# A change to a kernel

A Trainium2 kernel in raw Bass. Each change is traced through the code before it is run; then its result is given, and at the end why.

## The inputs

From the reference program:

~~~python
D_MODEL = 1024
BATCH = 1
SEQ = 256
DEPTH = 1
HEAD_DIM = 64
BRANCH_WIDTH = D_MODEL // 2
N_BRANCHES = 4
N_HEADS = BRANCH_WIDTH // HEAD_DIM
SSM_HEADS = N_HEADS
SSM_GROUPS = 2
SSM_STATE = 128
SSM_CONV = 4
SSM_CHUNK = 256
SSM_BC = SSM_GROUPS * SSM_STATE
SSM_CONV_DIM = BRANCH_WIDTH + 2 * SSM_BC
MOBA_BLOCK = 256
MOBA_TOPK = 3
MOBA_Q_CHUNK = 64
FOX_Q_BLOCK = 128
SWA_WINDOW = 128
SWA_KV_HEADS = 2
REL_BUCKETS = 32
REL_MAX_EXACT = REL_BUCKETS // 2
REL_MAX_DISTANCE = 1024
N_BIAS_HEADS = 2 * N_HEADS
D_FF = 256 * math.ceil(8 * D_MODEL / 3 / 256)
NORM_EPS = 1e-6
SPLIT_SIZES = (
    BRANCH_WIDTH,
    SSM_CONV_DIM,
    SSM_HEADS,
    3 * BRANCH_WIDTH,
    3 * BRANCH_WIDTH,
    N_HEADS,
    BRANCH_WIDTH,
    2 * SWA_KV_HEADS * HEAD_DIM,
    N_BRANCHES * D_MODEL,
)
D_IN_PROJ = sum(SPLIT_SIZES)
SPLIT_POINTS = [int(v) for v in np.cumsum(SPLIT_SIZES)[:-1]]
D_CONV = 1024
CONV_WIDTH = 31
RWKV_HEAD = 64
RWKV_HEADS = D_MODEL // RWKV_HEAD
def setup_inputs(seed=0):
    out = dict(first_inputs(seed))
    for name, value in second_inputs(seed + 1).items():
        if name != "x":
            out[name + "_2"] = value
    return out
def setup_inputs(seed=0):
    import zlib
    import numpy as np
    out = dict(_drawn_inputs(seed))
    spreads = {}
    factors = {'conv_b': 4.322,
     'sinks': 4.054,
     'ada_b_2': 8.0,
     'conv_b_2': 8.0,
     'conv_ln_g_2': 6.812,
     'conv_ln_b_2': 64.0,
     'rwkv_w2_2': 8.0,
     'rwkv_a0_2': 8.0,
     'rwkv_k_k_2': 18.558,
     'rwkv_k_a_2': 6.25,
     'rwkv_gn_g_2': 4.464,
     'rwkv_gn_b_2': 59.559}
    for name, (base, spread) in spreads.items():
        noise = np.random.default_rng([zlib.crc32(name.encode()), seed]).standard_normal(out[name].shape)
        drawn = base * np.exp(spread * noise) if base else spread * noise
        out[name] = jnp.asarray(drawn.astype(out[name].dtype))
    for name, factor in factors.items():
        out[name] = (out[name] * factor).astype(out[name].dtype)
    return out
~~~

## The kernel

This version passes the check below. Parts that the changes do not touch are left out, as marked.

~~~python
import math
from contextlib import ExitStack
import numpy as np
import concourse.bass as bass
from concourse import mybir
F32 = mybir.dt.float32
ACT = mybir.ActivationFunctionType
ALU = mybir.AluOpType
AX = mybir.AxisListType
T = 256
D = 1024
P = 128
KT = D // P
TT = T // P
# ... lines 15 to 26 left out
R_PAIRS = D // P
# ... lines 28 to 97 left out
    def __init__(self, sem, by=1):
        self.sem, self.by, self.n, self.value = sem, by, 0, {}
    def step(self, name):
        self.n += self.by
        assert self.value.get(name, self.n) == self.n, name
        self.value[name] = self.n
        return self.sem, self.by
    def upto(self, name):
        return self.sem, self.value.get(name, 1)
# ... lines 107 to 110 left out
    scalar_tensor_tensor = tensor_reduce = tensor_tensor_reduce = reciprocal = memset = dma_start = nothing
    wait_ge = then_inc = nothing
def build(nc, a, out):
    with ExitStack() as ctx:
        def sb(name, *shape):
            return ctx.enter_context(nc.sbuf_tensor(name, list(shape), F32))
        def tally(name, by=1):
            return Tally(ctx.enter_context(nc.semaphore(name)), by)
        pe, act, dve, pool = (tally("steps_done_by_" + n) for n in ("pe", "act", "dve", "pool"))
        N_SLOTS = 12
        in_slot = [tally(f"loads_into_slot{n}", 16) for n in range(N_SLOTS)]
        in_last = [tally(f"loads_into_last_rows{n}", 16) for n in range(2)]
        in_x = [tally(f"loads_into_x{t}", 16) for t in range(TT)]
        in_ident, in_cst, in_par, in_row, in_relb, in_cst1, in_wdv, in_hk, in_cst2, in_lo2, in_cmask, in_acb, in_cm, in_g, in_gate, in_fg = (
            tally("loads_into_" + n, 16)
            for n in ("ident", "cst", "par", "row", "relb", "cst1", "wdv", "hk", "cst2", "lo2", "cmask", "acb", "cm", "g", "gate_bias", "final_g"))
        in_ada = [tally(f"loads_into_ada{n}", 16) for n in range(2)]
# ... lines 128 to 133 stand in the diff
        to_out = tally("stores_to_out", 16)
        cst = sb("cst", P, NKEPT)
        par = sb("par", P, NPCOL)
        row = sb("row", P, NRCOL)
        bank = [ctx.enter_context(nc.psum_tensor(f"bank{n}", [P, 512], F32)) for n in range(8)]
        slots = sb("slots", P, N_SLOTS, D)
        slot = [slots[:, n, :] for n in range(N_SLOTS)]
        hT = sb("hT", P, KT, T)
        x = sb("x", P, TT, D)
        adaA = sb("adaA", P, 3 * D)
        stat = sb("stat", P, 6)
        small = sb("small", P, 89)
        sums = sb("sums", P, 24)
        warm = sb("warm", P, 1)
        relb = sb("relb", REL_BUCKETS, 2 * NH)
        sc = sb("sc", P, KT)
        padA = sb("padA", P, 30 + T)
        conv = sb("conv", P, T)
        th = sb("th", P, T)
# ... lines 153 to 158 stand in the diff
        def PC(name, j=0, n=1):
            return par[:, PCOL[name] + j:PCOL[name] + j + n]
        def view3(ap, n):
            return ap.rearrange("p (a b) -> p a b", b=n)
        def half(n):
            return bank[n][:, 0:T]
        ident, flip, ones = C("ident"), C("flip"), C("ones")
        cT = PC("c", 0, KT)
        pad1 = padA[:, 0:CONV1 - 1 + T]
        quarter = [(t, h) for t in range(TT) for h in range(2)]
        ARENA = 30800
        arena = sb("arena", P, ARENA)
        used = [0]
        def carve(*shape, rows=P):
            n = int(np.prod(shape))
            v = arena[0:rows, used[0]:used[0] + n]
# ... lines 175 to 267 left out
        def down_rows(j):
            if j == DOWN - 1:
                return [(arena[:, 32 * T + h * D:32 * T + (h + 1) * D], in_last[h]) for h in range(2)]
# ... lines 271 to 291 left out
        lw, en, odd = (carve(T) for _ in range(3))
# ... lines 293 to 296 left out
        eT = carve(R_PAIRS * CHUNKS)
# ... lines 298 to 339 left out
        NR = 9
        R_, K_, V_, VAL, GATE, OGP, ROG, GCP, GRP = range(NR)
        LNSUM, LNVAR = NR, NR + 1
        LAST = R_PAIRS - 1
        PAIR_OF = {"o": (OGP, ROG), "g": (GCP, GRP), "v": (VAL, GATE)}
        vraw = view3(x[:, 1, 512:], P)
        SUMS = {"o": osum, "g": bs, "v": [x[:, 0, 0:512], x[:, 0, 512:], x[:, 1, 0:512]]}
        NEXT, OWN = (VAL, GATE, K_, R_, V_), (OGP, ROG, GCP, GRP)
        ORDER = [(w, 0) for w in NEXT]
        for pair in range(R_PAIRS):
            ORDER += [(w, pair + 1) for w in NEXT if pair < LAST] + [(w, pair) for w in OWN if pair < LAST]
        ORDER += [(w, LAST) for w in (OGP, ROG, LNSUM, GCP, LNVAR, GRP)]
        PLACE = {wq: n for n, wq in enumerate(ORDER)}
# ... lines 353 to 416 left out
        def pre_pair(e, n):
            one, two = pre_banks(n)
            s2, s3, s4 = pre_sums(n)
# ... lines 420 to 425 left out
            e.wait_ge(*dve.upto(f"pre.s2.{n}"))
            quarter_product(e, one[:, 2, :], s2, xt[1]).then_inc(*pe.step(f"pre.q126.{n}"))
            e.wait_ge(*dve.upto(f"pre.s4.{n}"))
            quarter_product(e, two[:, 0, :], odd[:, 0:512], xt[0])
            quarter_product(e, two[:, 1, :], s3, xt[2])
            quarter_product(e, two[:, 2, :], s4, high[:, :, tokens(1)])
# ... lines 432 to 435 left out
        def pe_pre(e):
            e.wait_ge(*pool.upto("padA.zero"))
            keep_busy(e, 12, 7)
            e.wait_ge(*in_ident.upto("ident"))
            pe_norm1(e)
            e.wait_ge(*in_wdv.upto("small"))
# ... lines 442 to 448 left out
            e.wait_ge(*in_relb.upto("relb"))
            e.wait_ge(*in_cst1.upto("cst1"))
# ... lines 451 to 455 left out
            e.wait_ge(*in_cst.upto("cst"))
# ... lines 457 to 474 left out
        def scores(e, b, i):
            q, k = qr[b], dk if b == "d" else ks[b]
            for t in range(TT):
                for hh, r in enumerate(HEAD_ROWS):
# ... lines 479 to 485 left out
        def weigh_two(e, i, one, two):
# ... lines 487 to 494 left out
            for t in range(TT):
                for hh, what in enumerate((one, two)):
# ... lines 497 to 503 left out
        def pe_heads(e, i):
            def gate_pair(n):
                even, odd = GATE_SLOTS[n]
                one, two = gate_banks(i)
                s2, s3, s4 = gate_sums(i, (n + 1) % 2)
# ... lines 509 to 517 left out
                quarter_product(e, one[:, 2, :], s2, xt[1]).then_inc(*pe.step(f"g126.{n}.{i}"))
# ... lines 519 to 524 left out
                quarter_product(e, two[:, 1, :], s3, xt[2])
                quarter_product(e, two[:, 2, :], s4, high[:, :, tokens(1)])
                quarter_product(e, two[:, 3, :], slot[odd][:, 512:], xt[3]).then_inc(*pe.step(f"g5734.{n}.{i}"))
            def slice_pair(b):
                even, odd = PAIR_SLOTS[b]
                one, two = pair_banks(b, i)
                s2, s3, s4 = pair_sums(b, i)
# ... lines 532 to 543 left out
                product(e, one[:, 2, :], s2, xt[1]).then_inc(*pe.step(f"q126.{b}.{i}"))
# ... lines 545 to 552 left out
                product(e, two[:, 1, :], s3, xt[2])
                product(e, two[:, 2, :], s4, high[:, :, tokens(1)])
# ... lines 555 to 617 left out
            if i == PAIRS - 1:
                e.wait_ge(*dve.upto("ya.sq"))
                sum_channels(e, half(4), sqs, W // P).then_inc(*pe.step("ya.sum"))
# ... lines 621 to 743 left out
        def pe_gate_up(e, n):
            g, u = raw_slots(n)
            one, two = (view3(bank[2 * (n % 2) + b][:, :], P) for b in range(2))
            s1, s2, s3, s4 = weight_sums(n)
# ... lines 748 to 758 left out
            quarter_product(e, one[:, 1, :], s2, t2).then_inc(*pe.step(f"p26.{n}"))
# ... lines 760 to 768 left out
            quarter_product(e, two[:, 1, :], s3, t3)
            e.wait_ge(*dve.upto(f"ws4.{n}"))
            quarter_product(e, two[:, 2, :], s4, high[:, :, tokens(1)])
# ... lines 772 to 817 left out
        def pe_norm34(e):
# ... lines 819 to 836 left out
            e.wait_ge(*act.upto("norm4.s3.0"))
            e.wait_ge(*dve.upto("norm4.s7.0"))
            low_rank_half(0)
            e.wait_ge(*in_slot[VAL].upto("rw%d.0" % VAL))
            half_project(e, proj(VAL, 0), slot[VAL], 0)
            e.wait_ge(*in_slot[GATE].upto("rw%d.0" % GATE))
            half_project(e, proj(GATE, 0), slot[GATE], 0)
            turn_tokens_of(e, "norm4", 6, 1)
            low_rank_half(1).then_inc(*pe.step("lora"))
            half_project(e, proj(VAL, 0), slot[VAL], 1).then_inc(*pe.step(f"p{VAL}.0"))
            half_project(e, proj(GATE, 0), slot[GATE], 1).then_inc(*pe.step(f"p{GATE}.0"))
# ... lines 848 to 866 left out
        def read_out(e, n):
            if n >= 0:
# ... lines 869 to 871 left out
                elif w in (VAL, GATE) and q > 1:
                    e.wait_ge(*dve.upto(f"vq11.{q}" if w == VAL else f"vq1221.{q}"))
                elif w in (OGP, ROG) and q < LAST:
                    e.wait_ge(*dve.upto(f"oq11.{q}" if w == OGP else f"oq1221.{q}"))
                elif w in (OGP, ROG, LNSUM, LNVAR):
                    e.wait_ge(*dve.upto({OGP: f"og.{q}", ROG: f"rg.{q}", LNSUM: "ln.mean", LNVAR: "ln.ms"}[w]))
                else:
                    name = {VAL: "hv", GATE: "cth", R_: "own.r", K_: "own.k", V_: "own.v", GCP: "gc", GRP: "gr"}[w]
                    e.wait_ge(*act.upto(f"{name}.{q}"))
        def projection(e, w, q):
            n = PLACE[w, q]
            e.wait_ge(*in_slot[w].upto(f"rw{w}.{q}"))
            read_out(e, n - 2)
            for k in range(KT):
                end = e.matmul(proj(w, q), slot[w][:, k * P:(k + 1) * P], hT[:, k, :], start=k == 0, stop=k == KT - 1)
                if k == KT - 1:
                    end.then_inc(*pe.step(f"p{w}.{q}"))
                yield
        def gate_banks_of(q):
            return [view3(bank[PLACE[w, q] % 2][:, :], P) for w in (GCP, GRP)]
        def output_banks_of(q):
            return [view3(bank[PLACE[w, q] % 2][:, :], P) for w in (OGP, ROG)]
        def value_banks_of(q):
            return [view3(bank[PLACE[w, q] % 2][:, :], P) for w in (VAL, GATE)]
        def own_pair(e, what, q):
            even, odd = PAIR_OF[what]
            one, two = {"g": gate_banks_of, "o": output_banks_of, "v": value_banks_of}[what](q)
# ... lines 899 to 904 stand in the diff
                if n == 0:
                    e.wait_ge(*in_slot[even].upto(f"rw{even}.{q}"))
# ... lines 907 to 920 stand in the diff
                        end.then_inc(*pe.step(f"{what}126.{q}" if n == 2 else f"p{odd}.{q}"))
                    if k % 2:
                        yield
        def layer_sum(e, w, src):
            if w == LNSUM:
                e.wait_ge(*pool.upto(f"csum.{LAST}"))
            else:
                e.wait_ge(*act.upto("ln.sq"))
            read_out(e, PLACE[w, LAST] - 2)
            n = src.shape[1]
            for k in range(n):
                end = e.matmul(proj(w, LAST), ones, src[:, k, :], start=k == 0, stop=k == n - 1)
                if k == n - 1:
                    end.then_inc(*pe.step("ln.sum" if w == LNSUM else "ln.var"))
                yield
        EARLY = {0: (9, 2), 1: (10, 3), 2: (11, 4), 3: (3, 0), 4: (4, 1)}
# ... lines 937 to 952 left out
        def pe_first(e):
# ... lines 954 to 961 left out
            e.wait_ge(*in_cst2.upto("cst2"))
# ... lines 963 to 966 left out
            e.matmul(half(5), C("pair"), rn, start=True, stop=True).then_inc(*pe.step("kk.sum.0"))
# ... lines 968 to 987 left out
        def pe_rwkv(e, j):
            p = j - 1
            levels, chain, more = j < R_PAIRS, j > 0, j < LAST
# ... lines 991 to 1126 left out
            if levels:
# ... lines 1128 to 1132 left out
                if more:
                    e.wait_ge(*act.upto(f"kk.sq.{j + 1}"))
                    e.matmul(half(5), C("pair"), rn, start=True, stop=True).then_inc(*pe.step(f"kk.sum.{j + 1}"))
# ... lines 1136 to 1202 left out
        def conv_pair(e, n):
            (even, _), (odd, _) = OUT_C[2 * n], OUT_C[2 * n + 1]
            one, two = CONV_BANKS
            s2, s3, s4 = cs[n % 2]
# ... lines 1207 to 1217 left out
            quarter_product(e, one[:, 2, :], s2, ct[1]).then_inc(*pe.step(f"c126.{n}"))
# ... lines 1219 to 1223 left out
            quarter_product(e, two[:, 1, :], s3, ct[2])
            quarter_product(e, two[:, 2, :], s4, high[:, :, tokens(1)])
# ... lines 1226 to 1255 left out
        def tensor(e):
# ... lines 1257 to 1264 left out
            for j in range(R_PAIRS + 1):
# ... lines 1266 to 1269 left out
        def act_pre(e):
            e.dma_start(x[:, 1, :], a["x"][P:2 * P, :]).then_inc(*in_x[1].step("x"))
            e.dma_start(ident, a["cst"][:, 0:P]).then_inc(*in_ident.step("ident"))
            e.dma_start(par[:, :], a["par"]).then_inc(*in_par.step("par"))
            e.dma_start(row[:, :], a["row"].to_broadcast([P, NRCOL])).then_inc(*in_row.step("row"))
            e.wait_ge(*pool.upto("warm"))
            sqrt_table(e, "norm1")
            e.wait_ge(*in_x[0].upto("x"))
            e.activation(xn[:, 0, :], x[:, 0, :], ACT.Square, accum_out=stat[:, 0:1]).then_inc(*act.step("norm1.sq0"))
            e.dma_start(cst1, a["cst"][:, NKEPT:NFIRST]).then_inc(*in_cst1.step("cst1"))
            e.wait_ge(*dve.upto("norm1.ms"))
            e.activation(stat[:, 2:4], stat[:, 2:4], ACT.Sqrt).then_inc(*act.step("norm1.sd"))
            e.wait_ge(*in_x[1].upto("x"))
            e.wait_ge(*dve.upto("norm1.rs"))
            e.activation(xn[:, 1, 0:512], x[:, 1, 0:512], ACT.Copy, scale=stat[:, 5:6]).then_inc(*act.step("norm1.x2"))
            e.dma_start(cst[:, P:], a["cst"][:, P:NKEPT]).then_inc(*in_cst.step("cst"))
            e.dma_start(cmask, a["cst"][:, CCOL["cmask"]:CCOL["cmask"] + P]).then_inc(*in_cmask.step("cmask"))
            e.wait_ge(*in_par.upto("par"))
# ... lines 1288 to 1291 left out
            e.wait_ge(*in_row.upto("row"))
# ... lines 1293 to 1314 left out
        def act_heads(e, i):
# ... lines 1316 to 1325 left out
            def second_weights():
                e.wait_ge(*dve.upto(f"r.1.{i}"))
                for n, b in enumerate("bcd"):
# ... lines 1329 to 1385 left out
            for n, (b, done) in enumerate((("b", "pv.c0b1"), ("c", "pv.c0b1"), ("d", "pv.y0d1"))):
# ... lines 1387 to 1389 left out
            for hh, r in enumerate(HEAD_ROWS):
# ... lines 1391 to 1399 left out
        def act_squares(e, tag, t, src, rows, at, order=(0, 1)):
            for h in order:
                n = 2 * t + h
                e.wait_ge(*dve.upto(f"{rows}.{n}"))
                e.activation(xn[:, t, columns_half(h)], src[:, t, columns_half(h)], ACT.Square,
                             accum_out=sums[:, at + n:at + n + 1]).then_inc(*act.step(f"{tag}.sq{n}"))
        def act_norm2(e):
            sqrt_table(e, "norm2")
            for t in range(TT):
# ... lines 1409 to 1413 left out
                e.activation(sums[:, 4 + t:5 + t], sums[:, 4 + t:5 + t], ACT.Sqrt, scale=1.0 / D).then_inc(*act.step(f"norm2.sd{t}"))
# ... lines 1415 to 1439 left out
        def act_norm34(e):
            def deviations(t):
                e.wait_ge(*dve.upto(f"norm3.ms{t}"))
                e.activation(sums[:, 20 + t:21 + t], sums[:, 16 + t:17 + t], ACT.Sqrt, scale=1.0 / D).then_inc(*act.step(f"norm3.sd{t}"))
                e.wait_ge(*dve.upto(f"norm4.ms{t}"))
                e.activation(sums[:, 22 + t:23 + t], sums[:, 22 + t:23 + t], ACT.Sqrt).then_inc(*act.step(f"norm4.sd{t}"))
# ... lines 1446 to 1479 left out
        def act_kk(e, j):
            e.wait_ge(*pe.upto(f"kk.sum.{j}"))
# ... lines 1482 to 1501 left out
        def act_value(e, q):
            e.wait_ge(*pe.upto(f"p{VAL}.{q}"))
            if q:
                e.wait_ge(*dve.upto(f"conv.u.{q - 1}"))
            e.activation(hv, proj(VAL, q), ACT.Copy, scale=0.5).then_inc(*act.step(f"hv.{q}"))
        def act_gate(e, q):
            e.wait_ge(*pe.upto(f"p{GATE}.{q}"))
            if q:
                e.wait_ge(*dve.upto(f"conv.u.{q - 1}"))
            e.activation(cth, proj(GATE, q), ACT.Tanh, scale=0.5).then_inc(*act.step(f"cth.{q}"))
        def act_value_product(e, q):
            e.wait_ge(*pe.upto(f"v126.{q}"))
            if q == 2:
                e.wait_ge(*to_x.upto("x.1"))
# ... lines 1516 to 1538 left out
        def act_rwkv(e, j):
            p = j - 1
            levels, chain, more, last = j < R_PAIRS, j > 0, j < LAST, j == LAST
# ... lines 1542 to 1547 left out
            def half_gate(w, to, name, q):
                e.wait_ge(*pe.upto(f"p{w}.{q}"))
                e.activation(to, proj(w, q), ACT.Tanh, scale=0.5).then_inc(*act.step(f"{name}.{q}"))
# ... lines 1551 to 1558 left out
            if levels and chain:
                for w, to, by in (("gc", GC[:, p, :], 0.5), ("gr", GR[:, p, :], -0.5)):
                    e.wait_ge(*dve.upto(f"bq1221.{p}"))
                    e.activation(to, to, ACT.Tanh, scale=by).then_inc(*act.step(f"{w}.{p}"))
# ... lines 1563 to 1574 left out
            if last:
                half_gate(OGP, OG[:, j, :], "og.th", j)
            if j == R_PAIRS:
# ... lines 1578 to 1597 left out
            if 1 < j < R_PAIRS:
# ... lines 1599 to 1608 left out
            if more:
                for n, (to, name) in enumerate(((OG[:, j, :], "og.th"), (rg[j % 3], "rg.th"))):
                    e.wait_ge(*dve.upto(f"oq1221.{j}"))
                    e.activation(to, flat(oraw[:, 2 * n:2 * n + 2, :]), ACT.Tanh, scale=0.5).then_inc(*act.step(f"{name}.{j}"))
# ... lines 1613 to 1634 left out
        def act_out(e):
# ... lines 1636 to 1638 left out
            def squares(row, c, n):
                e.wait_ge(*dve.upto(f"x3.{n}"))
                e.activation(squared[n][:, 0:c.stop - c.start], x[:, row, c], ACT.Square, accum_out=sums[:, n:n + 1]).then_inc(*act.step(f"norm5.sq{n}"))
            def deviation(t):
                e.wait_ge(*dve.upto(f"norm5.ms{t}"))
                e.activation(sums[:, 6 + t:7 + t], sums[:, 6 + t:7 + t], ACT.Sqrt, scale=1.0 / D).then_inc(*act.step(f"norm5.sd{t}"))
# ... lines 1645 to 1660 left out
            e.activation(ytok[:, 1, 512:], ytok[:, 1, 512:], ACT.Copy, scale=sums[:, 9:10]).then_inc(*act.step("y1.1"))
        def scalar(e):
# ... lines 1663 to 1669 left out
            for j in range(R_PAIRS + 1):
                act_rwkv(e, j)
            act_out(e)
        def dve_norm1(e):
            e.wait_ge(*in_x[1].upto("x"))
# ... lines 1675 to 1680 left out
            e.wait_ge(*in_x[0].upto("x"))
# ... lines 1682 to 1685 left out
            e.wait_ge(*in_par.upto("par"))
# ... lines 1687 to 1700 left out
        def dve_pre(e):
            def pre_weights(n):
                s2, s3, s4 = pre_sums(n)
# ... lines 1704 to 1706 left out
                e.tensor_tensor(s3, a11, a21, ALU.subtract).then_inc(*dve.step(f"pre.s3.{n}"))
                e.wait_ge(*dve.upto(f"pre.s3.{n}"))
                e.tensor_tensor(a21, a21, a22, ALU.add).then_inc(*dve.step(f"pre.s1.{n}"))
                e.wait_ge(*dve.upto(f"pre.s1.{n}"))
                e.tensor_tensor(s2, a21, a11, ALU.subtract).then_inc(*dve.step(f"pre.s2.{n}"))
                e.wait_ge(*dve.upto(f"pre.s2.{n}"))
                e.tensor_tensor(s4, a12, s2, ALU.subtract).then_inc(*dve.step(f"pre.s4.{n}"))
# ... lines 1714 to 1736 left out
            e.wait_ge(*in_row.upto("row"))
# ... lines 1738 to 1788 left out
        def dve_heads(e, i):
# ... lines 1790 to 1795 left out
            def maxima(b):
                n = "bcd".index(b)
                e.wait_ge(*pe.upto(f"s.{b}.{i}"))
                for hh in range(2):
# ... lines 1800 to 1804 left out
                    for t, (at, m) in enumerate(((0, P), (P, T))):
# ... lines 1806 to 1814 left out
            def first_weights():
                e.wait_ge(*dve.upto(f"r.0.{i}"))
                for n, b in enumerate("bcd"):
# ... lines 1818 to 1830 left out
            def decays(hh):
# ... lines 1832 to 1834 left out
                for t, (at, n) in enumerate(((0, T), (T, P))):
                    e.tensor_scalar(dec[hh][:, at:at + n], acb[:, hh, T - n:T], acum[:, t, 2 * i + hh:2 * i + hh + 1], 0.0,
                                    ALU.subtract, ALU.min).then_inc(*dve.step(f"d{hh}{t}.{i}"))
            def slice_sums(n):
                even, odd = GATE_SLOTS[n]
                s2, s3, s4 = gate_sums(i, (n + 1) % 2)
# ... lines 1841 to 1849 left out
                e.tensor_tensor(s3, a11, a21, ALU.subtract).then_inc(*dve.step(f"gs3.{n}.{i}"))
# ... lines 1851 to 1853 left out
                e.tensor_tensor(s2, a21, a11, ALU.subtract).then_inc(*dve.step(f"gs2.{n}.{i}"))
                e.wait_ge(*dve.upto(f"gs2.{n}.{i}"))
                e.tensor_tensor(s4, a12, s2, ALU.subtract).then_inc(*dve.step(f"gs4.{n}.{i}"))
# ... lines 1857 to 1870 left out
            def pair_weights(b, i):
                even, odd = PAIR_SLOTS[b]
                s2, s3, s4 = pair_sums(b, i)
# ... lines 1874 to 1880 left out
                e.tensor_tensor(s3, a11, a21, ALU.subtract).then_inc(*dve.step(f"qs3.{b}.{i}"))
# ... lines 1882 to 1884 left out
                e.tensor_tensor(s2, a21, a11, ALU.subtract).then_inc(*dve.step(f"qs2.{b}.{i}"))
                e.wait_ge(*dve.upto(f"qs2.{b}.{i}"))
                e.tensor_tensor(s4, a12, s2, ALU.subtract).then_inc(*dve.step(f"qs4.{b}.{i}"))
# ... lines 1888 to 1911 left out
            else:
# ... lines 1913 to 1916 left out
                e.wait_ge(*in_hk.upto("hk"))
# ... lines 1918 to 1971 left out
            if i == PAIRS - 1:
                e.wait_ge(*pe.upto("ya.sum"))
# ... lines 1974 to 2009 left out
        def dve_norm2(e, t):
# ... lines 2011 to 2015 left out
            if t == 0:
                for h in range(TT):
                    e.wait_ge(*in_x[h].upto("x again"))
# ... lines 2019 to 2043 left out
            e.tensor_scalar(sums[:, 4 + t:5 + t], sums[:, 2 * t:2 * t + 1], sums[:, 2 * t + 1:2 * t + 2], 1e-6 * D,
                            ALU.add, ALU.add).then_inc(*dve.step(f"norm2.ms{t}"))
            e.wait_ge(*act.upto(f"norm2.sd{t}"))
            e.reciprocal(sums[:, 6 + t:7 + t], sums[:, 4 + t:5 + t]).then_inc(*dve.step(f"norm2.rs{t}"))
            e.wait_ge(*dve.upto(f"norm2.rs{t}"))
            for h in range(2):
                c = columns_half(h)
                e.tensor_scalar(xn[:, t, c], x[:, t, c], sums[:, 6 + t:7 + t], None, ALU.mult).then_inc(*dve.step(f"norm2.x{2 * t + h}"))
# ... lines 2052 to 2068 left out
        def quarter_sums(e, to, tag, normed):
# ... lines 2070 to 2072 left out
            e.tensor_tensor(to[0], b12, b11, ALU.subtract).then_inc(*dve.step(f"{tag}1"))
            e.tensor_tensor(to[2], b22, b12, ALU.subtract).then_inc(*dve.step(f"{tag}3"))
            e.wait_ge(*dve.upto(f"{tag}1"))
            e.tensor_tensor(to[1], b22, to[0], ALU.subtract).then_inc(*dve.step(f"{tag}2"))
            e.wait_ge(*dve.upto(f"{tag}2"))
            e.tensor_tensor(to[3], b21, to[1], ALU.subtract).then_inc(*dve.step(f"{tag}4"))
        def dve_weight_sums(e, n):
            g, u = raw_slots(n)
            s1, s2, s3, s4 = weight_sums(n)
# ... lines 2082 to 2090 left out
            e.tensor_tensor(s2, s1, slot[g][:, 0:512], ALU.subtract).then_inc(*dve.step(f"ws2.{n}"))
            e.wait_ge(*dve.upto(f"ws2.{n}"))
            e.tensor_tensor(s4, slot[g][:, 512:], s2, ALU.subtract).then_inc(*dve.step(f"ws4.{n}"))
            e.tensor_tensor(s3, slot[g][:, 0:512], slot[u][:, 0:512], ALU.subtract).then_inc(*dve.step(f"ws3.{n}"))
# ... lines 2095 to 2197 left out
        def dve_residual(e, t):
            for h in range(2):
                c = columns_half(h)
                e.scalar_tensor_tensor(out=x[:, t, c], in0=x2[:, t, c], scalar=sums[:, 20 + t:21 + t], in1=grow[:, c],
                                       op0=ALU.mult, op1=ALU.mult).then_inc(*dve.step(f"norm3.x{2 * t + h}"))
        def dve_norm34(e):
            dve_block1_rows(e, 0)
            for t in range(TT):
# ... lines 2206 to 2212 left out
                for n in (first, last):
                    c = columns_half(n % 2)
                    e.wait_ge(*act.upto(f"norm3.sq{n}"))
                    if n == last:
                        e.tensor_scalar(sums[:, 16 + t:17 + t], sums[:, 8 + first:9 + first], sums[:, 8 + n:9 + n], 1e-6 * D,
                                        ALU.add, ALU.add).then_inc(*dve.step(f"norm3.ms{t}"))
                        e.wait_ge(*dve.upto(f"norm4.sum{first}"))
                    e.tensor_tensor_reduce(out=xn[:, t, c], in0=xn[:, t, c], in1=gsq[:, c], scale=1.0,
                                           scalar=sums[:, 12 + first:13 + first] if n == last else 0.0, op0=ALU.mult, op1=ALU.add,
                                           accum_out=sums[:, 12 + n:13 + n]).then_inc(*dve.step(f"norm4.sum{n}"))
                e.wait_ge(*dve.upto(f"norm3.ms{t}"))
                e.reciprocal(sums[:, 18 + t:19 + t], sums[:, 16 + t:17 + t]).then_inc(*dve.step(f"norm3.r{t}"))
                e.wait_ge(*dve.upto(f"norm4.sum{last}"))
                e.wait_ge(*dve.upto(f"norm3.r{t}"))
                e.tensor_scalar(sums[:, 22 + t:23 + t], sums[:, 12 + last:13 + last], sums[:, 18 + t:19 + t], 1e-6,
                                ALU.mult, ALU.add).then_inc(*dve.step(f"norm4.ms{t}"))
                e.wait_ge(*act.upto(f"norm3.sd{t}"))
                e.reciprocal(sums[:, 20 + t:21 + t], sums[:, 20 + t:21 + t]).then_inc(*dve.step(f"norm3.rs{t}"))
                e.wait_ge(*act.upto(f"norm4.sd{t}"))
                e.reciprocal(sums[:, 22 + t:23 + t], sums[:, 22 + t:23 + t]).then_inc(*dve.step(f"norm4.rs{t}"))
                e.wait_ge(*dve.upto(f"norm3.rs{t}"))
                e.wait_ge(*dve.upto(f"norm4.rs{t}"))
                for h in range(2):
                    c = columns_half(h)
                    e.tensor_scalar(xn[:, t, c], x2[:, t, c], sums[:, 20 + t:21 + t], sums[:, 22 + t:23 + t],
# ... lines 2238 to 2322 left out
        def dve_first(e):
# ... lines 2324 to 2326 left out
            e.wait_ge(*in_cst2.upto("cst2"))
# ... lines 2328 to 2340 left out
            for n in (act.upto("norm4.s3.1"), dve.upto("norm4.s7.1"), pe.upto("lora")):
# ... lines 2342 to 2348 left out
        def dve_rwkv(e, j):
            p, g = j - 1, j - 2
            levels, chain, more, last, end = j < R_PAIRS, j > 0, j < LAST, j == LAST, j == R_PAIRS
# ... lines 2352 to 2382 left out
            def og_silu():
                e.wait_ge(*act.upto(f"og.th.{j}"))
                raw = flat(oraw[:, 0:2, :]) if more else proj(OGP, j)
                e.scalar_tensor_tensor(out=OG[:, j, :], in0=OG[:, j, :], scalar=1.0, in1=raw, op0=ALU.add, op1=ALU.mult).then_inc(*dve.step(f"og.{j}"))
# ... lines 2387 to 2394 left out
            def other_value_sums(q):
                two = value_banks_of(q)[1]
                e.wait_ge(*pe.upto(f"p{GATE}.{q}"))
# ... lines 2398 to 2551 left out
            if last:
                e.wait_ge(*pe.upto("ln.sum"))
# ... lines 2554 to 2571 left out
            if 1 < j < R_PAIRS:
# ... lines 2573 to 2586 left out
        def conv_slice_sum(e, n, k):
            (even, _), (odd, _) = OUT_C[2 * n], OUT_C[2 * n + 1]
            s2, s3, s4 = cs[n % 2]
            a11, a12, a21, a22 = (slot[s][:, columns_half(h)] for s in (even, odd) for h in range(2))
            if k == 0:
# ... lines 2592 to 2595 left out
                e.tensor_tensor(s3, a11, a21, ALU.subtract).then_inc(*dve.step(f"cs3.{n}"))
# ... lines 2597 to 2599 left out
            elif k == 2:
                e.wait_ge(*dve.upto(f"cs1.{n}"))
                e.tensor_tensor(s2, a21, a11, ALU.subtract).then_inc(*dve.step(f"cs2.{n}"))
            else:
                e.wait_ge(*dve.upto(f"cs2.{n}"))
                e.tensor_tensor(s4, a12, s2, ALU.subtract).then_inc(*dve.step(f"cs4.{n}"))
# ... lines 2606 to 2621 left out
        def dve_out(e):
# ... lines 2623 to 2686 left out
            def gated(row, c, what, name):
                e.wait_ge(*in_x[row].upto("x from scratch"))
# ... lines 2689 to 2716 left out
            for h in range(2):
# ... lines 2718 to 2720 left out
                if h == 0:
                    e.wait_ge(*act.upto("norm5.sq0"))
                    e.wait_ge(*act.upto("norm5.sq1"))
                    e.tensor_scalar(sums[:, 6:7], sums[:, 0:1], sums[:, 1:2], 1e-6 * D, ALU.add, ALU.add).then_inc(*dve.step("norm5.ms0"))
            e.wait_ge(*in_fg.upto("final_g"))
            e.wait_ge(*act.upto("norm5.sd0"))
            e.reciprocal(sums[:, 8:9], sums[:, 6:7]).then_inc(*dve.step("norm5.rs0"))
            e.wait_ge(*act.upto("norm5.sq2"))
            e.wait_ge(*act.upto("norm5.sq3"))
            e.tensor_scalar(sums[:, 5:6], sums[:, 2:3], sums[:, 3:4], 1e-6 * D, ALU.add, ALU.add).then_inc(*dve.step("norm5.s23"))
            e.wait_ge(*dve.upto("norm5.rs0"))
            def scaled(row, c, name):
                e.scalar_tensor_tensor(out=ytok[:, row, c], in0=x[:, row, c], scalar=sums[:, 8 + row:9 + row], in1=fg_row[:, c],
# ... lines 2734 to 2737 left out
            e.tensor_tensor(sums[:, 7:8], sums[:, 5:6], sums[:, 4:5], ALU.add).then_inc(*dve.step("norm5.ms1"))
            scaled(0, c1, "y0.1")
            e.wait_ge(*act.upto("norm5.sd1"))
            e.reciprocal(sums[:, 9:10], sums[:, 7:8]).then_inc(*dve.step("norm5.rs1"))
            e.wait_ge(*dve.upto("norm5.rs1"))
            scaled(1, c0, "y1.0")
        def vector(e):
# ... lines 2745 to 2751 left out
            for j in range(R_PAIRS + 1):
# ... lines 2753 to 2799 left out
            for n in "krv":
                e.memset(pads[n], 0.0).then_inc(*pool.step(f"pad.{n}.zero"))
            e.memset(ex, math.exp(MID)).then_inc(*pool.step("ex.first"))
        def pool_hidden_sums(e, j):
            s, even, odd = us[j % 5], u_tile[2 * j], u_tile[2 * j + 1]
            e.wait_ge(*dve.upto(f"u{2 * j + 1}"))
            if j >= 5:
                e.wait_ge(*pe.upto(f"down{j - 5}"))
            e.tensor_tensor(s[:, 0, :], even[:, tokens(1)], odd[:, tokens(1)], ALU.add).then_inc(*pool.step(f"us1.{j}"))
            e.tensor_tensor(s[:, 2, :], even[:, tokens(0)], even[:, tokens(1)], ALU.subtract).then_inc(*pool.step(f"us3.{j}"))
            e.wait_ge(*pool.upto(f"us1.{j}"))
            e.tensor_tensor(s[:, 1, :], s[:, 0, :], even[:, tokens(0)], ALU.subtract).then_inc(*pool.step(f"us2.{j}"))
            e.wait_ge(*pool.upto(f"us2.{j}"))
            e.tensor_tensor(s[:, 3, :], odd[:, tokens(0)], s[:, 1, :], ALU.subtract).then_inc(*pool.step(f"us4.{j}"))
        def pool_ffn(e):
            for n in range(PLAIN, FF_TILES):
                if n == PLAIN + 1:
# ... lines 2817 to 2825 stand in the diff
            from_odd = a["w_rwkv"][j * NR + odd, :, :]
            s1 = slot[odd][:, 0:512]
            e.wait_ge(*in_slot[odd].upto(f"rw{odd}.{j}"))
            e.dma_start(s1, from_odd[:, 512:], accum_op=ALU.add).then_inc(*added[what][0].step(f"sum1.{j}"))
            e.wait_ge(*in_sum[what][1].upto(f"a11.{j}"))
            e.dma_start(s3, from_odd[:, 0:512], accum_op=ALU.add).then_inc(*added[what][2].step(f"sum3.{j}"))
        def later_additions(e, what, j):
            even, odd = PAIR_OF[what]
            s2, s3, s4 = SUMS[what]
            s1 = slot[odd][:, 0:512]
            e.wait_ge(*in_sum[what][0].upto(f"a11.{j}"))
            e.wait_ge(*added[what][0].upto(f"sum1.{j}"))
            e.dma_start(s2, s1, accum_op=ALU.add).then_inc(*added[what][1].step(f"sum2.{j}"))
        def last_additions(e, what, j):
            s2, s3, s4 = SUMS[what]
            e.wait_ge(*in_sum[what][2].upto(f"a12.{j}"))
            e.wait_ge(*added[what][1].upto(f"sum2.{j}"))
            e.dma_start(s4, s2, accum_op=ALU.add).then_inc(*added[what][3].step(f"sum4.{j}"))
        def pool_rwkv(e, j):
            e.wait_ge(*act.upto(f"N.{j}"))
            e.tensor_tensor(Nt, Nt, each(cst2_of("st")), ALU.mult).then_inc(*pool.step(f"Nd.m.{j}"))
            e.wait_ge(*pool.upto(f"Nd.m.{j}"))
            e.tensor_tensor(Nt, Nt, each(cst2_of("unit")), ALU.add).then_inc(*pool.step(f"Nd.{j}"))
# ... lines 2849 to 2866 stand in the diff
            else:
                e.wait_ge(*pool.upto(f"csum.{j - 1}"))
                e.tensor_tensor(csum, csum, CU[:, j, :], ALU.add).then_inc(*pool.step(f"csum.{j}"))
            if j == LAST:
                e.wait_ge(*dve.upto("ln.mean"))
                e.tensor_tensor(CU[:, 0:4, :], CU[:, 0:4, :], t1.unsqueeze(1).to_broadcast([P, 4, T]), ALU.subtract).then_inc(*pool.step("ln.c0"))
        def pool_last(e):
            for j in range(KT // 2):
                s, even, odd = mz[j], mT[:, 2 * j, :], mT[:, 2 * j + 1, :]
                first, second = OUT_Z[2 * j], OUT_Z[2 * j + 1]
                e.wait_ge(*dve.upto(f"r{max(2 * j + 1, 4)}"))
                e.tensor_tensor(s[:, 0, :], even[:, tokens(1)], odd[:, tokens(1)], ALU.add).then_inc(*pool.step(f"mz1.{j}"))
                e.tensor_tensor(s[:, 2, :], even[:, tokens(0)], even[:, tokens(1)], ALU.subtract).then_inc(*pool.step(f"mz3.{j}"))
                e.wait_ge(*pool.upto(f"mz1.{j}"))
                e.tensor_tensor(s[:, 1, :], s[:, 0, :], even[:, tokens(0)], ALU.subtract).then_inc(*pool.step(f"mz2.{j}"))
                e.wait_ge(*pool.upto(f"mz2.{j}"))
                e.tensor_tensor(s[:, 3, :], odd[:, tokens(0)], s[:, 1, :], ALU.subtract).then_inc(*pool.step(f"mz4.{j}"))
# ... lines 2884 to 2891 left out
        def gpsimd(e):
# ... lines 2893 to 2902 left out
            e.wait_ge(*in_cst2.upto("cst2"))
            for j in range(R_PAIRS):
                pool_rwkv(e, j)
            pool_last(e)
        def load(e, n, src, name, rows=P, width=D):
            to = slot[n][0:rows, 0:width]
            return e.dma_start(to if len(src.shape) == 2 else view3(to, P), src).then_inc(*in_slot[n].step(name))
        def sp_pre(e):
            e.dma_start(x[:, 0, :], a["x"][0:P, :]).then_inc(*in_x[0].step("x"))
            e.dma_start(wdv[:, :, 0:P], view3(a["w_pre"][6, :, :], P)).then_inc(*in_wdv.step("dv"))
            e.dma_start(wdv[:, :, P:], view3(a["w_small"], 2 * NH)).then_inc(*in_wdv.step("small"))
            e.dma_start(relb[:, :], a["rel_bias"]).then_inc(*in_relb.step("relb"))
# ... lines 2915 to 2923 left out
            e.dma_start(Hk, bass.AP(g_dram, 0, [[1, P], [3 * P, 2 * NH], [1, T]])).then_inc(*in_hk.step("hk"))
        def sp_heads(e, i):
# ... lines 2926 to 2938 left out
            def head_load(n, i):
# ... lines 2940 to 2950 left out
                for hh, r in enumerate(HEAD_ROWS):
# ... lines 2952 to 3001 left out
        def sp_mix(e):
            free = {0: f"q5734.b.{PAIRS - 1}", 1: f"q5734.b.{PAIRS - 1}", 2: f"q5734.v.{PAIRS - 1}", 3: f"q5734.v.{PAIRS - 1}"}
            for m in range(KT):
# ... lines 3005 to 3009 left out
                if m in (3, 4):
                    e.dma_start(x[:, m - 3, :], a["x"][(m - 3) * P:(m - 2) * P, :]).then_inc(*in_x[m - 3].step("x again"))
        def sp_block2_constants(e, n):
# ... lines 3013 to 3019 left out
            if n == 11:
                e.dma_start(cst2, a["cst"][:, NFIRST:CCOL["cmask"]]).then_inc(*in_cst2.step("cst2"))
# ... lines 3022 to 3024 left out
            if n == 15:
                e.dma_start(lo2, a["lora2"].rearrange("k p n -> p k n")).then_inc(*in_lo2.step("lo2"))
            if n == 17:
                e.wait_ge(*pool.upto("lo2w.zero"))
                e.dma_start(lo2w[0:HD, :, :], a["lora2"][:, 0:HD, :].rearrange("k p n -> p k n")).then_inc(*in_lo2.step("w2"))
                e.dma_start(lo2w[HD:HD + 1, :, :], a["w0"].rearrange("o (k n) -> o k n", n=P)).then_inc(*in_lo2.step("w0"))
        def sp_ffn(e):
            free = (f"br0.{KT - 1}", f"br1.{KT - 1}", f"br2.{KT - 1}", f"br3.{KT - 1}")
            for n in range(FF_TILES):
                for h, what in enumerate("gu"):
                    s = raw_slots(n)[h]
                    if PLAIN <= n < PLAIN + 2:
                        e.wait_ge(*pe.upto("out.p3"))
                        e.wait_ge(*dve.upto(f"wo.t4.{n - PLAIN}"))
                        e.wait_ge(*pool.upto(f"wo.t3.{n - PLAIN}"))
                    else:
# ... lines 3041 to 3046 stand in the diff
                    e.dma_start(to, a["w_down"][(2 * j + h) * P:(2 * j + h + 1) * P, :]).then_inc(*loads.step(f"wd{2 * j + h}"))
                if j == DOWN - 2:
                    e.wait_ge(*pe.upto(f"down{LATE - 1}"))
                    load(e, N_SLOTS - 1, a["w_lora"], "wlora")
        def sp_rwkv(e):
            free = {R_: f"down{LATE}", K_: f"down{LATE}", VAL: f"down{BY_PRODUCT - 1}", V_: f"down{BY_PRODUCT - 1}",
                    GATE: "down.p1", ROG: "down.p1", GRP: "down.p5", OGP: "down.p3", GCP: "down.p3"}
            summed = {R_: LATE, K_: LATE, VAL: BY_PRODUCT - 1, V_: BY_PRODUCT - 1, GATE: BY_PRODUCT, ROG: DOWN - 2,
# ... lines 3055 to 3061 stand in the diff
                e.dma_start(s2, src[:, 0:512]).then_inc(*in_sum[what][0].step(f"a11.{j}"))
                e.dma_start(s3, src[:, 0:512]).then_inc(*in_sum[what][1].step(f"a11.{j}"))
                e.dma_start(s4, src[:, 512:]).then_inc(*in_sum[what][2].step(f"a12.{j}"))
            def load_projection(w, j):
                e.wait_ge(*pe.upto(f"p{DONE_BY.get(w, w)}.{j - 1}" if j else free[w]))
                if j == 0 and w in summed:
# ... lines 3068 to 3073 stand in the diff
                e.wait_ge(*dve.upto(f"norm3.x{2 * t}"))
                e.wait_ge(*dve.upto(f"norm3.x{2 * t + 1}"))
                e.dma_start(x_dram.ap()[t * P:(t + 1) * P, :], x[:, t, :]).then_inc(*to_x.step(f"x.{t}"))
            for w in NEXT:
                load_projection(w, 1)
            for what in "og":
                load_sums(what, 0)
# ... lines 3081 to 3089 stand in the diff
                    load_projection(w, j)
                    if w in (ROG, GRP) and j < LAST:
                        load_sums("o" if w == ROG else "g", j)
        def sp_out(e):
            def load_rwkv(m, s):
                load(e, s, a["w_y"][2 * m + 1, :, :], f"wr{m}")
            def load_conv(m):
                load(e, OUT_C[m][0], a["w_y"][2 * m, :, :], f"wc{m}")
            e.wait_ge(*pe.upto(f"p{GRP}.{LAST - 1}"))
            for m in range(3):
                load_rwkv(m, EARLY[m][0])
            e.wait_ge(*pe.upto(f"p{GATE}.{LAST}"))
            load_rwkv(3, EARLY[3][0])
            load_rwkv(4, EARLY[4][0])
            e.wait_ge(*act.upto(f"cth.{LAST}"))
            for t in range(TT):
                e.dma_start(x[:, t, :], x_dram.ap()[t * P:(t + 1) * P, :]).then_inc(*in_x[t].step("x from scratch"))
            for m, before in enumerate((K_, R_, V_, OGP, ROG, GCP, GRP)):
# ... lines 3108 to 3112 left out
                e.wait_ge(*pe.upto(before))
                load_rwkv(m, OUT_R[m][0])
            for k, before in enumerate(("c5734.2", "c5734.2", "c5734.3", "c5734.3", "r0", "r1", "r2", "r3")):
                e.wait_ge(*pe.upto(before))
                load(e, OUT_Z[k], a["w_out2"][:, :, k * P:(k + 1) * P].rearrange("n p c -> p n c"), f"wz{k}")
            for name, by in (("y0.0", dve), ("y0.1", dve), ("y1.1", act), ("y1.0", dve)):
                t, h = int(name[1]), int(name[3])
                e.wait_ge(*by.upto(name))
                e.dma_start(out[t * P:(t + 1) * P, columns_half(h)], ytok[:, t, columns_half(h)]).then_inc(*to_out.step(name))
            e.wait_ge(*to_out.upto("y1.0"))
        def sync(e):
            sp_pre(e)
            for i in range(PAIRS):
                sp_heads(e, i)
            sp_mix(e)
            sp_ffn(e)
            sp_rwkv(e)
# ... lines 3130 to 3136 stand in the diff
        @block.tensor
        def _(e):
            tensor(e)
        @block.scalar
        def _(e):
            scalar(e)
        @block.vector
        def _(e):
            vector(e)
        @block.gpsimd
        def _(e):
            gpsimd(e)
        @block.sync
        def _(e):
            sync(e)
def col_slices(w, starts):
    k = w.shape[0] // P
# ... lines 3154 to 3157 left out
def layouts(w):
# ... lines 3159 to 3199 left out
    for i in range(R_PAIRS):
        starts += [s + i * P for s in (TS0, TS0 + D, TS0 + 2 * D, VAL0, GATE0, OG0, ROG0, GC0, GR0)]
    o["w_rwkv"] = col_slices(wi, starts)
# ... lines 3203 to 3209 left out
def kernel(**inputs):
# ... lines 3211 to 3214 left out
    aps = {n: nc.dram_tensor("in_" + n, v.shape, mybir.dt.from_np(v.dtype), kind="ExternalInput").ap() for n, v in arrays.items()}
    out = nc.dram_tensor("out_y", (T, D), F32, kind="ExternalOutput").ap()
# ... lines 3217 to 3219 left out
~~~

## The check

Each version is built for the chip and then run in the instruction-level simulator with its race detector on. The run must end, and the outputs must be finite and agree with the reference within bounds. A version can fail by a data race, a semaphore race, a deadlock, NaN or inf, wrong values, a read of memory that it has not written, or a refusal by the build. The simulator fills memory that was never written with NaN and refuses most reads of bytes that still belong to an earlier tile.

## Change 1, to the kernel above

~~~diff
--- before.py
+++ after.py
@@ -128,6 +128,7 @@
         in_sum = {w: [tally(f"loads_into_sum{n}_{w}", 16) for n in range(3)] for w in "ogv"}
         added = {w: [tally(f"additions_into_sum{n}_{w}", 16) for n in range(4)] for w in "ogv"}
         to_x = tally("stores_to_x", 16)
+        to_vsum = tally("copies_to_value_sums", 16)
         to_g = tally("stores_to_g", 16)
         to_cum = tally("stores_to_cum", 16)
         to_rows = tally("stores_to_rows", 16)
@@ -153,6 +154,7 @@
         g_dram = nc.dram_tensor("g_scratch", [2 * NH, 3 * P], F32, kind="Internal")
         cum_dram = nc.dram_tensor("cum_scratch", [2 * NH, 3 * P], F32, kind="Internal")
         rows_dram = nc.dram_tensor("rows_scratch", [2, D], F32, kind="Internal")
+        vsum_dram = nc.dram_tensor("value_sums_scratch", [R_PAIRS - 2, 4, P, 512], F32, kind="Internal")
         x_dram = nc.dram_tensor("x_scratch", [T, D], F32, kind="Internal")
         def C(name, n=P, rows=P, off=0):
             return cst[0:rows, CCOL[name] + off:CCOL[name] + off + n]
@@ -899,6 +901,10 @@
             s2, s3, s4 = SUMS[what]
             low, high = hT[:, 0:4, :], hT[:, 4:8, :]
             first, second = slot[even], slot[odd]
+            if what == "v":
+                sums = (in_slot[odd].upto(f"rw{odd}.{q}"), in_sum["v"][0].upto(f"s2.{q}"), in_sum["v"][1].upto(f"s3.{q}"), in_sum["v"][2].upto(f"s4.{q}"))
+            else:
+                sums = tuple(added[what][k].upto(f"sum{k + 1}.{q}") for k in range(4))
             parts = ((one, 0, first[:, 0:512], low[:, :, tokens(0)]), (one, 1, first[:, 512:], high[:, :, tokens(0)]), (one, 2, s2, bt[1]),
                      (two, 0, second[:, 0:512], bt[0]), (two, 1, s3, bt[2]), (two, 2, s4, high[:, :, tokens(1)]), (two, 3, second[:, 512:], bt[3]))
             for n, (out, at, w, rhs) in enumerate(parts):
@@ -907,14 +913,14 @@
                     read_out(e, PLACE[even, q] - 2)
                 if n == 2:
                     e.wait_ge(*dve.upto("bt4"))
-                    e.wait_ge(*added[what][1].upto(f"sum2.{q}"))
+                    e.wait_ge(*sums[1])
                 if n == 3:
-                    e.wait_ge(*added[what][0].upto(f"sum1.{q}"))
+                    e.wait_ge(*sums[0])
                     read_out(e, PLACE[odd, q] - 2)
                 if n == 4:
-                    e.wait_ge(*added[what][2].upto(f"sum3.{q}"))
+                    e.wait_ge(*sums[2])
                 if n == 5:
-                    e.wait_ge(*added[what][3].upto(f"sum4.{q}"))
+                    e.wait_ge(*sums[3])
                 for k in range(4):
                     end = e.matmul(out[:, at, :], w[:, k * P:(k + 1) * P], rhs[:, k, :], start=k == 0, stop=k == 3)
                     if k == 3 and n in (2, 6):
@@ -2817,9 +2823,29 @@
                     pool_norm34(e)
                 if n % 2 == 0 and 4 <= n < 14:
                     pool_hidden_sums(e, n // 2 - 2)
+                if 14 <= n < 14 + R_PAIRS - 2:
+                    value_slice_additions(e, n - 12)
+                if 20 <= n < 20 + R_PAIRS - 2:
+                    value_later_additions(e, n - 18)
+                if 26 <= n < 26 + R_PAIRS - 2:
+                    value_last_additions(e, n - 24)
             for j in range(1, DOWN):
                 if j < DOWN - 4:
                     pool_hidden_sums(e, j + 4)
+        def value_slice_additions(e, q):
+            from_odd = a["w_rwkv"][q * NR + GATE, :, :]
+            if q == 2:
+                e.wait_ge(*to_vsum.upto(f"copy4.{LAST}"))
+            e.dma_start(vsum_dram.ap()[q - 2, 0], from_odd[:, 512:], accum_op=ALU.add).then_inc(*added["v"][0].step(f"sum1.{q}"))
+            e.dma_start(vsum_dram.ap()[q - 2, 2], from_odd[:, 0:512], accum_op=ALU.add).then_inc(*added["v"][2].step(f"sum3.{q}"))
+        def value_later_additions(e, q):
+            if q == 2:
+                e.wait_ge(*added["v"][0].upto(f"sum1.{LAST}"))
+            e.dma_start(vsum_dram.ap()[q - 2, 1], vsum_dram.ap()[q - 2, 0], accum_op=ALU.add, max_dma_last_dim=4096).then_inc(*added["v"][1].step(f"sum2.{q}"))
+        def value_last_additions(e, q):
+            if q == 2:
+                e.wait_ge(*added["v"][1].upto(f"sum2.{LAST}"))
+            e.dma_start(vsum_dram.ap()[q - 2, 3], vsum_dram.ap()[q - 2, 1], accum_op=ALU.add, max_dma_last_dim=4096).then_inc(*added["v"][3].step(f"sum4.{q}"))
         def slice_additions(e, what, j):
             even, odd = PAIR_OF[what]
             s2, s3, s4 = SUMS[what]
@@ -2849,18 +2875,9 @@
             e.wait_ge(*pool.upto(f"Nd.{j}"))
             e.tensor_tensor(Zs[j % 2], Nt, each(cst2_of("first")), ALU.mult).then_inc(*pool.step(f"Z0.{j}"))
             if j < LAST:
-                slice_additions(e, "o", j)
-                slice_additions(e, "g", j)
-                later_additions(e, "o", j)
-                if j < LAST - 1:
-                    slice_additions(e, "v", j + 2)
-                later_additions(e, "g", j)
-                last_additions(e, "o", j)
-                if j < LAST - 1:
-                    later_additions(e, "v", j + 2)
-                last_additions(e, "g", j)
-                if j < LAST - 1:
-                    last_additions(e, "v", j + 2)
+                for additions in (slice_additions, later_additions, last_additions):
+                    for what in "og":
+                        additions(e, what, j)
             e.wait_ge(*dve.upto(f"taps.{j}"))
             if j == 0:
                 e.tensor_copy(csum, CU[:, 0, :]).then_inc(*pool.step("csum.0"))
@@ -3041,6 +3058,11 @@
                         e.wait_ge(*pe.upto(free[s] if n < PLAIN else f"u{n - 4}" if n < 4 + PLAIN else f"p5734.{n - 4}"))
                     load(e, s, a["w_gu"][2 * n + h, :, :], f"w{what}{n}")
                 sp_block2_constants(e, n)
+                if 6 <= n < 6 + R_PAIRS - 2:
+                    q = n - 4
+                    even, odd = (a["w_rwkv"][q * NR + w, :, :] for w in (VAL, GATE))
+                    for k, part_of in enumerate((odd[:, 0:512], even[:, 0:512], even[:, 0:512], even[:, 512:])):
+                        e.dma_start(vsum_dram.ap()[q - 2, k], part_of).then_inc(*to_vsum.step(f"copy{k + 1}.{q}"))
             for j in range(DOWN):
                 e.wait_ge(*pe.upto(f"p5734.{FF_TILES - 4 + j}" if j < 4 else f"down{3 if j == DOWN - 1 else j - 4}"))
                 for h, (to, loads) in enumerate(down_rows(j)):
@@ -3055,7 +3077,7 @@
                       OGP: BY_PRODUCT, GCP: DOWN - 2}
             DONE_BY = {GCP: GRP, OGP: ROG, VAL: GATE}
             def load_sums(what, j):
-                if j == (2 if what == "v" else 0):
+                if j == 0:
                     e.wait_ge(*pe.upto("lora"))
                 even, (s2, s3, s4) = PAIR_OF[what][0], SUMS[what]
                 src = a["w_rwkv"][j * NR + even, :, :]
@@ -3068,6 +3090,16 @@
                     e.wait_ge(*dve.upto(f"wt3.{summed[w]}"))
                     e.wait_ge(*dve.upto(f"wt4.{summed[w]}"))
                 load(e, w, a["w_rwkv"][j * NR + w, :, :], f"rw{w}.{j}")
+            def load_values(q):
+                load_projection(VAL, q)
+                if q == 2:
+                    for k in range(4):
+                        e.wait_ge(*added["v"][k].upto(f"sum{k + 1}.{LAST}"))
+                e.wait_ge(*pe.upto(f"p{GATE}.{q - 1}"))
+                e.dma_start(slot[GATE][:, 512:], a["w_rwkv"][q * NR + GATE, :, 512:]).then_inc(*in_slot[GATE].step(f"rw{GATE}h.{q}"))
+                e.dma_start(slot[GATE][:, 0:512], vsum_dram.ap()[q - 2, 0]).then_inc(*in_slot[GATE].step(f"rw{GATE}.{q}"))
+                for k, to in enumerate(SUMS["v"]):
+                    e.dma_start(to, vsum_dram.ap()[q - 2, k + 1]).then_inc(*in_sum["v"][k].step(f"s{k + 2}.{q}"))
             for w in (R_, K_, VAL, V_, GATE, ROG, GRP, OGP, GCP):
                 load_projection(w, 0)
             for t in range(TT):
@@ -3081,9 +3113,7 @@
             e.wait_ge(*to_x.upto("x.1"))
             for j in range(1, R_PAIRS):
                 if j < LAST:
-                    load_projection(VAL, j + 1)
-                    load_projection(GATE, j + 1)
-                    load_sums("v", j + 1)
+                    load_values(j + 1)
                     for w in (K_, R_, V_):
                         load_projection(w, j + 1)
                 for w in OWN:
@@ -3130,7 +3160,7 @@
             sp_out(e)
         for program in (tensor, scalar, vector, gpsimd, sync):
             program(Dry())
-        for t in (pe, act, dve, pool, *in_sum["o"], *in_sum["g"], *in_sum["v"], *added["o"], *added["g"], *added["v"], to_x, *in_slot, *in_last, *in_x, in_ident, in_cst, in_par, in_row, in_relb, in_cst1, in_wdv, in_hk, in_cst2,
+        for t in (pe, act, dve, pool, *in_sum["o"], *in_sum["g"], *in_sum["v"], *added["o"], *added["g"], *added["v"], to_x, to_vsum, *in_slot, *in_last, *in_x, in_ident, in_cst, in_par, in_row, in_relb, in_cst1, in_wdv, in_hk, in_cst2,
                   in_lo2, in_cmask, in_acb, in_cm, in_g, in_gate, in_fg, to_rows, *in_ada, to_g, to_cum, to_out):
             t.n = 0
         block = ctx.enter_context(nc.Block())
~~~

### Trace

1. The diff, hunk by hunk.
- New tally `to_vsum` (step 16). New internal DRAM tensor `vsum_dram` [R_PAIRS - 2, 4, P, 512] = [6, 4, 128, 512].
- `own_pair`: for "v" the four waits become `in_slot[odd]` "rw4.q" and `in_sum["v"][0..2]` "s2/s3/s4.q". "o" and "g" keep `added`.
- `pool_ffn`: three windows on n call `value_slice_additions`, `value_later_additions` and `value_last_additions`. These are accumulate DMAs into `vsum_dram`, counted on `added["v"][0..3]`.
- `pool_rwkv`: the "v" additions go. "o" and "g" still run as slice, later, last.
- `sp_ffn`: for n = 6..11, four DRAM-to-DRAM copies per q on `to_vsum`.
- `load_sums`: the `lora` wait is now for j == 0 only.
- `load_values(q)` replaces VAL, GATE and `load_sums("v")`. It waits on all four `added["v"]` and loads slot[GATE] in two halves and SUMS["v"].
- The reset list gains `to_vsum`.

2. Constants. `R_PAIRS = D // P = 8`, `LAST = 7`, so q runs 2..7 and q - 2 runs 0..5, inside the 6 planes. `R_, K_, V_, VAL, GATE` = 0..4, so slot 4 is GATE. `vsum_dram` holds 6 MiB in DRAM, with no SBUF growth.

3. `sp_ffn` copies. `6 <= n < 12` gives q = n - 4 = 2..7. The parts are k=0 odd[:, 0:512], k=1 and k=2 even[:, 0:512], k=3 even[:, 512:]. `to_vsum` steps 16 per copy, so "copy4.7" is 6·4·16 = 384, the total. Pool waits for the total, so no partial mix of increments can meet it. That closes the order between the copies and the first accumulates.

4. Are the sums the right ones? With a11, a12 the halves of even and a21, a22 those of odd: plane 0 = a21 + a22 and plane 2 = a11 + a21. Plane 1 = a11 + plane 0 and plane 3 = a12 + plane 1. The old SBUF route did the same: s1 = odd low + odd high, s3 = a11 + odd low, s2 = a11 + s1, s4 = a12 + s2. The formulas match. Accumulating DMAs issued from gpsimd are legal (the Trainium skill's DMA page ties accumulation to SWDGE).

5. The pool windows need FF_TILES, whose defining line is left out. The printed lines fix it.
- The reference has `D_FF = 256 * math.ceil(8 * D_MODEL / 3 / 256)` = 256·11 = 2816, which is 22 tiles of 128.
- `sp_ffn` loads `a["w_down"][(2 * j + h) * P:...]` for j < DOWN, two row tiles per j. 22 tiles give DOWN = 11.
- `w_gu` is indexed `2 * n + h` for n < FF_TILES, one gate and one up slice per hidden tile. Each `pool_hidden_sums(j)` takes `u_tile[2 * j]` and `u_tile[2 * j + 1]`. Hence FF_TILES = 2·DOWN = 22.
- The arena fixes no count. `down_rows` puts its last rows at 32·T.

6. The windows with `for n in range(PLAIN, FF_TILES)`, last trip n = 21.
- Slice: `14 <= n < 20` gives n = 14..19, q = 2..7. All six run. `added["v"][0]` and `[2]` reach 96.
- Later: `20 <= n < 26`. Only n = 20 and 21 exist, so q = 2 and 3 run. `added["v"][1]` reaches 32, and q = 4..7 are never issued.
- Last: `26 <= n < 32`. No n qualifies, so `value_last_additions` is never called and `added["v"][3]` stays at 0.

7. Could another site issue them? `pool_rwkv` now calls the general additions only for "og". The following `for j in range(1, DOWN)` has only `pool_hidden_sums`. The old "v" calls in `pool_rwkv` are deleted. In the printed code nothing else steps `added["v"][3]`.

8. What does the wait become? `upto` returns `self.value.get(name, 1)`. "sum4.7" is never registered in the dry programs, so no assertion stops the build, and the target is the default 1.
In `load_values(2)`, reached from `sp_rwkv` at j = 1, SP first loads VAL and then runs k = 0..3:
- k=0: `sum1.7` = 96, met.
- k=1: `sum2.7` is missing, so the target is 1, met by the additions for q = 2 and 3.
- k=2: `sum3.7` = 96, met.
- k=3: `sum4.7` is missing, so the target is 1 against a semaphore that nothing increments. SP stops here for good.

9. Does the stop spread? SP's loads after that point include GATE for q = 2 and K_, R_, V_ for pair 2. PE's `own_pair` waits `in_sum["v"][0].upto("s2.2")`, also a load after that point, and stalls. ACT then waits on PE, for instance at `v126.2`. The final stores in `sp_out` are never issued. This is a hang on every schedule.

10. Could the k=1 wait fail first as a semaphore race? Its target 1 can be met by increments of either q = 2's or q = 3's addition, which are issued back to back with no wait between them. SP only passes a wait there, and the additions were issued in the FFN phase. A checker that flags a wait several DMAs can meet might report it, so it is possible. It has the same cause as the hang.

11. Remaining places. `own_pair` for q = 1 would want "s2.1", but `SUMS["v"]` was formerly also used from 2 up (`if j == (2 if what == "v" else 0)`), so pair 1 takes the plain route.
slot[GATE]'s two halves both step `in_slot[4]`, and "rw4.q" is the later total, so it covers both.
The loads into x[:, 0, 0:512], x[:, 0, 512:] and x[:, 1, 0:512] follow `to_x` "x.1" and `p4.{q-1}`. `vraw` is x[:, 1, 512:], which is disjoint.
The `lora` wait dropped for "v" still holds, since `load_sums("o", 0)` waits for it earlier on SP.

12. Were the sums complete, planes 1 and 3 would be right. As they stand, planes 1 (q ≥ 4) and 3 would be wrong values, but SP never gets to read them. The certain fault met first is SP's endless wait on `added["v"][3]`. The semaphore race of step 10 is only possible. The finding rests on FF_TILES = 22, derived from D_FF and the printed loads. The forecast is a deadlock.

Verdict before the run: it deadlocks (chance of passing: 6 in 100).

### Result

The version failed with a semaphore race.

~~~text
SemaphoreRace: SP (I-12181) waits for semaphore $156 additions_into_sum1_v >= 1, which can be met by Pool (I-11349) (incremented it to 16) and also by Pool (I-11350) (incremented it to 32): on hardware the wait may pass after either.
~~~

## Trying a fix

Steps 6, 8 and 10 found it: semaphore $156, `additions_into_sum1_v`, is `added["v"][1]`. Pool's I-11349 and I-11350 (16, 32) are the only `sum2` additions, for q = 2 and 3. SP's I-12181 waits for unregistered `sum2.7`, hence >= 1. Both windows must run into the DOWN loop.

~~~diff
--- before.py
+++ after.py
@@ -2824,13 +2824,16 @@
                 if n % 2 == 0 and 4 <= n < 14:
                     pool_hidden_sums(e, n // 2 - 2)
-                if 14 <= n < 14 + R_PAIRS - 2:
-                    value_slice_additions(e, n - 12)
-                if 20 <= n < 20 + R_PAIRS - 2:
-                    value_later_additions(e, n - 18)
-                if 26 <= n < 26 + R_PAIRS - 2:
-                    value_last_additions(e, n - 24)
+                value_additions(e, n)
             for j in range(1, DOWN):
                 if j < DOWN - 4:
                     pool_hidden_sums(e, j + 4)
+                value_additions(e, FF_TILES - 1 + j)
+        def value_additions(e, n):
+            if 14 <= n < 14 + R_PAIRS - 2:
+                value_slice_additions(e, n - 12)
+            if 20 <= n < 20 + R_PAIRS - 2:
+                value_later_additions(e, n - 18)
+            if 26 <= n < 26 + R_PAIRS - 2:
+                value_last_additions(e, n - 24)
         def value_slice_additions(e, q):
             from_odd = a["w_rwkv"][q * NR + GATE, :, :]
~~~

With FF_TILES = 22 and DOWN = 11, the second loop continues the count from 22 to 31. Six later and six last additions now run, so `sum2.7` and `sum4.7` both become 96, the totals. Pool's added waits depend only on earlier copies and additions, so no cycle appears. The remaining risk is a fault hidden behind SP's wait, in the split GATE load or the x buffers, or a left-out line. Chance of passing: 79 in 100.

The patched version passed the check.

The pass confirms that all six later and six last additions reach their totals and that the derived 22 and 11 suit the loops; the patched version was not run on a chip. It cures the fault and keeps the whole change, though the last additions end at the final trip of the DOWN loop. "Both windows must run into the DOWN loop" is too strong: by the code, issuing all six later additions at n = 20 and all six last ones at n = 21 would also reach the totals (not run). `upto` could refuse an unregistered name after the dry pass.

## Why change 1 failed

A wait for at least a count is a race when it can also be met by an increment that it did not count and that is ordered neither after the wait nor after the counted increments. That is the simulator's rule. Before the change `pool_rwkv` issued the "v" additions for j + 2 at every j below `LAST - 1`, so each name that `own_pair` awaited was registered with its own total.

A chip would be harmed. The Trainium skill's DMA page says that only the full increment means that all data has landed, and a target of 1 is partial. The k = 3 wait on `added["v"][3]` had no producer at all, so by the code it would never end (not run).

The trace in hindsight. Step 10 named the very wait and both increments. The false step is the ranking in steps 10 and 12: the race was called "only possible" and placed behind the hang. The loop `for k in range(4)` meets k = 1 before k = 3, and step 8 closed k = 1 with "met by the additions for q = 2 and 3" without asking which increment meets the target. Two DMAs issued back to back on one semaphore can both meet it, whatever its value when SP arrives. Step 10's remark that they were issued in the FFN phase does not order them before the wait.

The hang of steps 8 and 9 is a second fault that the first run did not reach. The patched version lacks it, since the same helper now carries `value_last_additions` through all six q.

To carry over. When DMA issues move into loop windows, count the trips against the loop's real bound and look up each awaited name: here an unregistered name becomes a wait for 1. Judge such waits in program order, because one that can also be met by an uncounted increment, ordered neither after the wait nor after the counted ones, is reported before a later wait that hangs.
